# A change to a kernel

A Trainium2 kernel in raw Bass. Each change is traced through the code before it is run; then its result is given, and at the end why.

## The inputs

From the reference program:

~~~python
D_MODEL = 1024
BATCH = 1
SEQ = 512
DEPTH = 1
CTX_LEN = 256
GRID_W = 64
HEAD_DIM = 128
N_HEADS_GDN = 4
N_HEADS_RET = 4
W_GDN = N_HEADS_GDN * HEAD_DIM
W_RET = N_HEADS_RET * HEAD_DIM
MIX_WIDTH = W_GDN + W_RET
IN_COLS = 4 * W_GDN + 4 * N_HEADS_GDN + 4 * W_RET
CONV_K = 5
CHUNK = 64
D_FF = ((8 * D_MODEL + 3 * 256 - 1) // (3 * 256)) * 256
ROPE_THETA = 10000.0
ROPE_SEQ_PAIRS = 16
ROPE_ROW_PAIRS = 24
ROPE_COL_PAIRS = 24
HALF = HEAD_DIM // 2
NORM_EPS = 1e-6
DEPTH_2 = 2
D_CONV = D_MODEL
CONV_GROUPS = 8
SHORT_CONV_K = 3
D_RNN = D_MODEL
RNN_HEADS = 4
RNN_HEAD_DIM = D_RNN // RNN_HEADS
RNN_CONV_K = 4
LRU_C = 8.0
N_BRANCH = 2
D_FF_2 = 2816
D_IN = 3 * D_CONV + 2 * D_RNN + N_BRANCH * D_MODEL
SPLITS = (D_CONV, 2 * D_CONV, 3 * D_CONV, 3 * D_CONV + D_RNN, 3 * D_CONV + 2 * D_RNN)
ALPHA = (2.0 * DEPTH_2) ** 0.25
BETA = (8.0 * DEPTH_2) ** -0.25
LN_EPS = 1e-5
_drawn_inputs = setup_inputs
def setup_inputs(seed=0):
    out = dict(first_inputs(seed))
    for name, value in second_inputs(seed + 1).items():
        if name != "x":
            out[name + "_2"] = value
    return out
def setup_inputs(seed=0):
    import zlib
    import numpy as np
    out = dict(_drawn_inputs(seed))
    spreads = {}
    factors = {'gdn_norm_g': 3.252,
     'ret_norm_g': 2.932,
     'b_merge_2': 4.31,
     'rc_b_2': 3.503,
     'rg_b_2': 6.706}
    for name, (base, spread) in spreads.items():
        noise = np.random.default_rng([zlib.crc32(name.encode()), seed]).standard_normal(out[name].shape)
        drawn = base * np.exp(spread * noise) if base else spread * noise
        out[name] = jnp.asarray(drawn.astype(out[name].dtype))
    for name, factor in factors.items():
        out[name] = (out[name] * factor).astype(out[name].dtype)
    return out
~~~

## The kernel

This version passes the check below. Parts that the changes do not touch are left out, as marked.

~~~python
from contextlib import ExitStack, contextmanager
import numpy as np
import concourse.bass as bass
from concourse import mybir
F32 = mybir.dt.float32
F32R = mybir.dt.float32r
U8 = mybir.dt.uint8
ALU = mybir.AluOpType
ACT = mybir.ActivationFunctionType
P = 128
D = 1024
KT = D // P
CTX, LAT = 256, 512
TOK = CTX + LAT
H = 4
NC = TOK // P
NCC = CTX // P
FF = 2816
FT = FF // P
# ... lines 20 to 25 left out
HSCALE = float(P) ** -0.5
TILES = 8
SLOTS, RAW = 4, 2
N_PROJ = 7 * H + 1 + H
N_B1 = N_PROJ + KT + 2 * FT + FT
N_LAYER = 2 * 3 * FT + 3 * KT + 5 * H + 4 * KT + KT
N_CHUNKS = N_B1 + LAYERS * N_LAYER
N_STREAM = N_CHUNKS + SLOTS
assert N_LAYER % SLOTS == 0
ADA_M = 6 * KT
# ... lines 36 to 40 left out
    return _o - n
C_COND, C_ADAB, C_GMIX, C_GFFN = _cols(2 * KT), _cols(ADA_M), _cols(KT), _cols(KT)
C_CONV, C_GDNG, C_RETG, C_FING = _cols(12 * 5), _cols(1), _cols(1), _cols(KT)
C_DTB, C_ALOG, C_RETL = _cols(8), _cols(8), _cols(8)
C_UP, C_DOWN = _cols(1), _cols(1)
C_LAY = _o
L_SC, L_RC, L_RCB, L_RGB, L_BM, L_LNG, L_LNB, L_AP, L_C8, L_N8 = 0, 24, 56, 64, 80, 96, 120, 144, 152, 160
# ... lines 48 to 57 stand in the diff
    @property
    def now(self):
        return self.base + self.k
@contextmanager
def rounds(engine, count, *pers):
    starts = [(t.base, t.k) for t, _ in pers]
    with engine.Fori(0, count) as i:
        for t, n in pers:
            t.base, t.k = i * n + (t.base + t.k), 0
        yield i
        for t, n in pers:
            assert t.k == n, (t.k, n)
    for (t, n), (base, k) in zip(pers, starts):
        t.base, t.k = base, k + count * n
def f32(ap):
    return ap.bitcast(F32)
def build(nc, x_in, stream, ada, params, consts, masks, rope, out, upto=99):
    ctx = ExitStack()
    with ctx:
        base = 16512
        KB = 1024
# ... lines 79 to 81 left out
        acts = at("acts", 0, [P, 34, 2, LAT], F32R)
# ... lines 83 to 104 left out
        XO = 136 * KB
        X = at("X", XO, [P, KT, LAT])
        big = [at(f"big{i}", XO + i * 3104, [P, 776]) for i in range(5)]
        WO = XO + 16 * KB
        w_hi = at("w_hi", WO, [P, SLOTS, TILES, P], F32R)
        w_lo = at("w_lo", WO + 16 * KB, [P, SLOTS, TILES, P], F32R)
        raw = at("raw", WO + 32 * KB, [P, RAW, TILES, P])
        MO = WO + 40 * KB
        ident = at("ident", MO, [P, P])
        ones = at("ones", MO + 512, [P, P])
# ... lines 115 to 123 left out
        epsc = at("epsc", so + 64 + 8 * ADA_M + 192, [P, 8])
        to = (so + 64 + 8 * ADA_M + 224 + 31) // 32 * 32
        tmp = [at(f"tmp{i}", to + i * 2 * KB, [P, LAT]) for i in range(4)]
# ... lines 127 to 133 left out
        ps = [ctx.enter_context(nc.psum_tensor(f"ps{i}", [P, 512], F32)) for i in range(8)]
        pair = lambda j: (acts[:, j, 0, :], acts[:, j, 1, :])
        def sem(name):
            return ctx.enter_context(nc.semaphore(name))
# ... lines 138 to 156 left out
        s_done = sem("done")
        s_dve = sem("dve")
# ... lines 159 to 175 left out
        s_hg = sem("hg")
        s_hh = sem("hh")
        s_hhi = sem("hhi")
        s_hi = sem("hi")
        s_hid = sem("hid")
# ... lines 181 to 190 left out
        s_lo = sem("lo")
        s_m2 = sem("m2")
        s_merge = sem("merge")
        s_mg = sem("mg")
        s_mh = sem("mh")
        s_mlo = sem("mlo")
        s_mod = sem("mod")
        s_msq = sem("msq")
        s_na = [sem(f"na{d}") for d in range(2)]
        s_nwT = [sem(f"nwT{d}") for d in range(2)]
        s_out = sem("out")
        s_pre = sem("pre")
        s_pread = sem("pread")
        s_prm = sem("prm")
        s_prod = sem("prod")
        s_qadd = sem("qadd")
# ... lines 207 to 220 left out
        s_rv = sem("rv")
        s_sig = sem("sig")
        s_sil = sem("sil")
        s_silu = sem("silu")
        s_spa = sem("spa")
        s_sq = sem("sq")
        s_sqadd = sem("sqadd")
# ... lines 228 to 233 stand in the diff
        s_turned = sem("turned")
        s_var = sem("var")
        s_vn = [sem(f"vn{d}") for d in range(2)]
        s_vp = [sem(f"vp{d}") for d in range(2)]
        s_wT = [sem(f"wT{d}") for d in range(2)]
        s_xc = sem("xc")
        s_xcf = sem("xcf")
        s_xch = sem("xch")
        s_xhi = sem("xhi")
        s_xin = sem("xin")
        s_xlo = sem("xlo")
        s_xn = sem("xn")
        s_xr = sem("xr")
        s_xres = sem("xres")
        s_y = sem("y")
        s_ya = sem("ya")
        s_yaf = sem("yaf")
        s_yah = sem("yah")
        s_yb = sem("yb")
# ... lines 253 to 255 left out
        items = [(kind, h) for kind in ("k", "v", "rk", "rq", "q", "z", "rg") for h in range(H)] + [("ab", 0)]
        WHOLE, CONV, NORMED, ROPED = ("k", "v", "rk", "ab"), ("k", "v", "q"), ("k", "q"), ("rk", "rq")
        count = lambda kinds: [sum(k in kinds for k, _ in items[:i + 1]) for i in range(len(items))]
        n_aux, n_c, n_conv = count(NORMED + ROPED), count(CONV + ROPED), count(CONV)
        n_last_rope = max(i for i, (k, _) in enumerate(items) if k in ROPED)
        pbuf = lambda j: big[j % 2]
# ... lines 262 to 268 stand in the diff
        def _(sp):
            sp.dma_start(prm[:, :], params).then_inc(s_prm, 16)
            sp.dma_start(xin[:, :, :], x_in).then_inc(s_xin, 16)
            def load_ada(g):
                if g >= ADA_GROUPS:
                    sp.wait_ge(s_ada_done, ADA_GROUP * (g - ADA_GROUPS + 1))
# ... lines 275 to 280 left out
            sp.dma_start(tmp[3][:, :], consts[:, 5 * P:9 * P]).then_inc(s_rm4, 16)
            sp.dma_start(ident[:, :], consts[:, 0:P]).then_inc(s_cst, 16)
            sp.dma_start(ones[:, :], consts[:, P:2 * P]).then_inc(s_cst, 16)
# ... lines 284 to 287 left out
            def load_chunk(n, slot):
                sp.dma_start(raw[:, slot, :, :].rearrange("p k n -> p (k n)"),
                             stream[bass.ds(n, 1), :, :].rearrange("a p n -> (a p) n")).then_inc(s_raw[slot], 16)
# ... lines 291 to 296 left out
            with rounds(sp, body, (split, RAW)) as i:
                for s in range(RAW):
                    sp.wait_ge(s_lo, split.up())
                    load_chunk(i * RAW + RAW + s, s)
            for n in range(RAW + body * RAW, N_STREAM):
                sp.wait_ge(s_lo, split.up())
                load_chunk(n, n % RAW)
        @block.gpsimd
        def _(pool):
            hi = Tally()
            def low_part(slot):
                pool.wait_ge(s_hi, hi.up())
                nc.gpsimd.tensor_tensor(w_lo[:, slot, :, :], raw[:, slot % RAW, :, :],
                                        f32(w_hi[:, slot, :, :]), ALU.subtract).then_inc(s_lo, 1)
# ... lines 311 to 316 left out
        def _(pe):
            mm = nc.tensor.matmul
            slot = [0]
            n_hi, n_lo = Tally(), Tally()
            def chunk(outs):
                s = slot[0] % SLOTS
                slot[0] += 1
                pe.wait_ge(s_hi, n_hi.up())
                for k in range(TILES):
                    for o, xh, xl, start, stop in outs(k):
                        mm(o, w_hi[:, s, k, :], xh, start=start, stop=False, skip_group_check=True)
                        mm(o, w_hi[:, s, k, :], xl, start=False, stop=False, skip_group_check=True)
                pe.wait_ge(s_lo, n_lo.up())
                for k in range(TILES):
                    for o, xh, xl, start, stop in outs(k):
                        last = mm(o, w_lo[:, s, k, :], xh, start=False, stop=stop, skip_group_check=True)
                last.then_inc(s_done, 1)
# ... lines 334 to 345 left out
            mm(ps[1][:, :], ones[:, :], big[2][:, CTX:TOK], start=True, stop=True).then_inc(s_ss, 1)
            pe.wait_ge(s_mod, 1)
            for i, (kind, h) in enumerate(items + [(None, 0)] * 2):
# ... lines 349 to 361 left out
                if i >= 2:
                    kind, h = items[i - 2]
                    j = i - 2
                    if kind in NORMED + ROPED:
# ... lines 366 to 369 left out
                        src = cbuf(j) if kind in NORMED else pbuf(j)
# ... lines 371 to 387 left out
            for q in range(H):
# ... lines 389 to 392 left out
                for t in range(NC):
                    for kk in range(2):
# ... lines 395 to 397 left out
                        xh, xl = (h1[:, k, a, t * P:(t + 1) * P] for a in range(2))
# ... lines 399 to 409 left out
            for j, (src, c) in enumerate(turned):
# ... lines 411 to 414 left out
                src = {"k": kT, "v": vfm, "rk": rkT}[src]
# ... lines 416 to 551 left out
            for j in range(2 * H):
                if j == 0:
                    pe.wait_ge(s_go[0], 4)
                    pe.wait_ge(s_go[1], 4)
                if j >= 2:
                    pe.wait_ge(s_hread, j - 1)
                pe.wait_ge(s_hsq, j + 1)
# ... lines 559 to 586 stand in the diff
                        acts[:, 8 + k, 1, :] if isinstance(k, int) else acts[:, bass.ds(k + 8, 1), 1, :]
                    pe.wait_ge(s_hid, n_hid.up())
                    pe.wait_ge(s_hi, n_hi.up())
                    for i, m in enumerate(seq):
                        if a and i == 4:
                            pe.wait_ge(s_prod, n_prod.now + 2)
# ... lines 593 to 631 stand in the diff
                    if h == 0:
                        pe.wait_ge(s_ya, n_mix["ya"].now)
                    if h:
                        pe.wait_ge(s_gelu, n_mix["gate"].up(2))
                    for j in range(4):
                        chunk(x_outs(ps[j]))
                    if h:
                        pe.wait_ge(s_sig, n_mix["half"].up())
                    pe.wait_ge(s_xc, n_mix["xc"].up(2))
                    def gates(t):
                        g, m, k = t // 4, (t // 2) % 2, t % 2
                        return [(ps[4 + 2 * g + m][:, :], *pair(32 + k), k == 0, k == 1)]
                    chunk(gates)
                n_mix["gate"].up(2)
                n_mix["half"].up(1)
                banks_read = (n_mix["gate"].now, n_mix["half"].now)
                ready = n_mix["yb"].up(KT)
                with rounds(pe, 4, (n_hi, 8), (n_lo, 8), (n_mix["merge"], 2)):
                    for j in range(2):
                        if j == 0:
                            pe.wait_ge(s_ya, n_mix["ya"].now)
                            pe.wait_ge(s_yb, ready)
                            pe.wait_ge(s_gelu, banks_read[0])
                            pe.wait_ge(s_sig, banks_read[1])
                        pe.wait_ge(s_merge, n_mix["merge"].up())
                        b = 4 * j
                        chunk(lambda k: [(ps[b][:, :], *pair(8 + k), k == 0, k == KT - 1)])
# ... lines 659 to 669 stand in the diff
            A = nc.scalar.activation
            step = Tally()
            def link(ins):
                ins.then_inc(s_act, 1)
                act.wait_ge(s_act, step.up())
            slot = [0]
            loaded, used = [Tally(), Tally()], Tally()
            def hi_part():
                s = slot[0] % SLOTS
                slot[0] += 1
                act.wait_ge(s_raw[s % RAW], loaded[s % RAW].up(16))
                A(w_hi[:, s, :, :], raw[:, s % RAW, :, :], ACT.Copy).then_inc(s_hi, 1)
            def done():
                act.wait_ge(s_done, used.up())
                hi_part()
            chunks = lambda n: ((used, n), (loaded[0], 8 * n), (loaded[1], 8 * n))
# ... lines 686 to 688 left out
            for k in range(KT):
                if k >= 2:
                    act.wait_ge(s_sqadd, k - 1)
                A(big[k % 2][:, 0:TOK], xin[:, k, :], ACT.Square).then_inc(s_sq, 1)
# ... lines 693 to 695 left out
            A(big[3][:, CTX:TOK], ps[1][:, :], ACT.Sqrt, scale=1.0 / D, bias=epsc[:, 0:1]).then_inc(s_std0, 1)
# ... lines 697 to 702 left out
            for i in range(n + 2):
                if i < n:
# ... lines 705 to 727 left out
                    elif kind in ROPED:
# ... lines 729 to 733 left out
                        act.sem_inc(s_pread, 1)
                        act.sem_inc(s_aux_in, 1)
# ... lines 736 to 743 left out
                if 0 <= j < n and items[j][0] in CONV:
                    kind, h = items[j]
                    act.wait_ge(s_cdone, n_c[j])
                    dst, c = {"k": kT, "q": qT, "v": vfm}[kind], cbuf(j)
# ... lines 748 to 799 left out
            A(tok[:, 6, :], ps[7][:, 192:240], ACT.Exp).then_inc(s_eG, 1)
# ... lines 801 to 813 left out
            for s in range(NC):
                both = [(d, order[d][s], 4 * d, gt[d]) for d in range(2)]
                for d, c, b, t in both:
                    act.wait_ge(s_dm[d], s + 1)
                    A(t[0][:, :, :], t[0][:, :, :], ACT.Exp).then_inc(s_e[d], 1)
                    if c >= NCC:
                        if s > NCC:
                            act.wait_ge(s_god[d], s - NCC)
                        A(t[6][:, :, :].rearrange("p h n -> p (h n)"), ps[b][:, :], ACT.Exp).then_inc(s_eg[d], 1)
# ... lines 823 to 838 left out
                for d, c, b, t in both:
                    act.wait_ge(s_wT[d], s + 1)
                    A(t[7][:, :, :].rearrange("p h n -> p (h n)"), ps[b][:, :], ACT.Copy,
                      scale=-1.0).then_inc(s_nwT[d], 1)
# ... lines 843 to 846 left out
            act.dma_start(X[:, :, :], x_in[:, :, CTX:TOK]).then_inc(s_xres, 16)
            for j in range(2 * H):
                src = (ogdn if j < H else oret)[:, j % H, :]
                if j >= 2:
                    act.wait_ge(s_hss, j - 1)
                A(tmp[j % 2][:, :], src, ACT.Square).then_inc(s_hsq, 1)
# ... lines 853 to 856 left out
                if j < H:
                    A(tmp[2][:, :], a[:, :], ACT.Sqrt, scale=1.0 / P, bias=epsc[:, 0:1]).then_inc(s_hstd, 1)
                else:
                    A(tmp[2][:, :], b[:, :], ACT.Square, scale=1.0 / P).then_inc(s_hm2, 1)
                    act.wait_ge(s_hvar, j - H + 1)
                    A(tmp[2][:, :], tmp[2][:, :], ACT.Sqrt, bias=epsc[:, 0:1]).then_inc(s_hstd, 1)
# ... lines 863 to 883 stand in the diff
                      ACT.Copy).then_inc(s_xhi, 1)
            def ffn():
                with rounds(act, FT // 2, *chunks(4), (prod, 2)) as i:
                    for j in range(2):
                        done()
                        A(tmp[0][:, :], ps[2 * j][:, :], ACT.Silu).then_inc(s_silu, 1)
                        done()
                        act.wait_ge(s_prod, 2 + prod.up())
                        A(acts[:, bass.ds(i * 2 + (8 + j), 1), 0, :], tmp[1][:, :], ACT.Copy).then_inc(s_hh, 1)
# ... lines 893 to 913 stand in the diff
                    A(mt[0][:, 0:LAT], ps[b][:, :], ACT.Copy).then_inc(s_cs, 1)
                    done()
                    done()
                    act.wait_ge(s_yaf, yaf.up())
                    A(acts[:, 8 + f, 0, :], mt[3][:, 0:LAT], ACT.Copy).then_inc(s_yah, 1)
                def rows(h, j):
                    done()
                    A(mt[j][:, 3:LAT + 3], ps[j][:, :], ACT.Copy).then_inc(s_xr, 1)
                def split_rows():
                    for j in range(2):
                        act.wait_ge(s_xcf, xcf.up())
                        A(acts[:, 32 + j, 0, :], mt[2 + j][:, 0:LAT], ACT.Copy).then_inc(s_xch, 1)
                def split_h(h):
                    for j in range(2):
                        act.wait_ge(s_hg, hg.up())
                        A(acts[:, 16 + 2 * h + j, 0, :], mt[4 + j][:, 0:LAT], ACT.Copy).then_inc(s_ybh, 1)
                def roots():
                    act.wait_ge(s_m2, m2.up())
                    for j in range(2):
                        A(mt[8 + j][:, 0:LAT], mt[8 + j][:, 0:LAT], ACT.Sqrt).then_inc(s_root, 1)
                for h in range(H):
# ... lines 935 to 939 left out
                    for j in range(2):
# ... lines 941 to 943 left out
                        if h:
                            act.wait_ge(s_yb, yb.up())
                        A(mt[4 + j][:, 0:LAT], ps[2 + j][:, :], ACT.Gelu_apprx_tanh).then_inc(s_gelu, 1)
                    done()
                    for j in range(2):
                        f = 2 * h + j
                        A(mt[6 + j][:, 0:LAT], ps[4 + j][:, :], ACT.Sigmoid, bias=lay[:, L_RGB + f:L_RGB + f + 1])
                        last = A(mt[8 + j][:, 0:LAT], ps[6 + j][:, :], ACT.Sigmoid,
                                 bias=lay[:, L_RGB + KT + f:L_RGB + KT + f + 1])
                    last.then_inc(s_sig, 1)
                    act.wait_ge(s_sig, sig.up())
                    for j in range(2):
                        f = 2 * h + j
                        A(mt[10 + j][:, 0:LAT], mt[8 + j][:, 0:LAT], ACT.Exp, scale=lay[:, L_C8 + f:L_C8 + f + 1])
                        A(mt[12 + j][:, 0:LAT], mt[8 + j][:, 0:LAT], ACT.Tanh,
                          scale=lay[:, L_N8 + f:L_N8 + f + 1]).then_inc(s_ath, 1)
                roots()
                split_h(H - 1)
                yb.up(2)
                with rounds(act, 4, *chunks(8), (merge, 2)) as i:
                    for j in range(2):
                        b, m = 4 * j, i * 2 + j
                        done()
                        done()
                        A(tmp[0][:, :], ps[b + 1][:, :], ACT.Sigmoid,
                          bias=lay[:, bass.ds(m + L_BM, 1)]).then_inc(s_mg, 1)
                        done()
                        done()
                        A(tmp[1][:, :], ps[b + 3][:, :], ACT.Sigmoid,
# ... lines 973 to 983 stand in the diff
        def _(dve):
            V = nc.vector
            TT, TS, STT, CP = V.tensor_tensor, V.tensor_scalar, V.scalar_tensor_tensor, V.tensor_copy
            step = Tally()
            def link(ins):
                ins.then_inc(s_dve, 1)
                dve.wait_ge(s_dve, step.up())
            flat = lambda t: t[:, :, :].rearrange("p h n -> p (h n)")
            for j, v in ((0, EPS), (1, P * EPS), (2, 0.0), (3, 0.0), (4, LN_EPS)):
                last = V.memset(epsc[:, j:j + 1], v)
# ... lines 994 to 999 stand in the diff
            for k in range(KT):
                dve.wait_ge(s_sq, k + 1)
                if k == 0:
                    CP(acc[:, 0:TOK], big[0][:, 0:TOK]).then_inc(s_sqadd, 1)
                else:
                    dve.wait_ge(s_sqadd, k)
                    TT(acc[:, 0:TOK], acc[:, 0:TOK], big[k % 2][:, 0:TOK], ALU.add).then_inc(s_sqadd, 1)
            dve.wait_ge(s_sqadd, KT)
            dve.sem_inc(s_acc, 1)
            dve.wait_ge(s_prm, 16)
            dve.wait_ge(s_ada_done, ADA_M)
            link(TT(mod[:, :, :], ps[0][:, 0:2 * ADA_M].rearrange("p (m v) -> p m v", v=2),
                    prm[:, C_ADAB:C_ADAB + ADA_M].unsqueeze(2).to_broadcast([P, ADA_M, 2]), ALU.add))
# ... lines 1013 to 1017 left out
            dve.sem_inc(s_mod, 1)
            for k in range(KT):
# ... lines 1020 to 1022 left out
                TS(b[:, CTX:TOK], xin[:, k, CTX:TOK], coef[:, 0, k:k + 1], mod[:, k, 0:1], ALU.mult,
                   ALU.add).then_inc(s_hval, 1)
                dve.wait_ge(s_hhi, k + 1)
                TT(h1[:, k, 1, :], b[:, 0:TOK], f32(h1[:, k, 0, :]), ALU.subtract).then_inc(s_h1, 1)
            n = len(items)
            for i in range(n + 2):
                if i < n and items[i][0] in CONV + ROPED:
# ... lines 1030 to 1046 left out
                    else:
                        if n_c[i] == 2 * H + 1:
                            dve.wait_ge(s_rope, 16)
                        dst, o, m = (rkT, 0, TOK) if kind == "rk" else (rqT, 2 * TOK, LAT)
                        TT(dst[:, h, :], b[:, 0:m], rope_sb[:, o:o + m], ALU.mult).then_inc(s_cdone, 1)
# ... lines 1052 to 1054 left out
                if j >= 0 and items[j][0] in NORMED:
                    kind, h = items[j]
                    dst, m = (kT, TOK) if kind == "k" else (qT, LAT)
                    dve.wait_ge(s_aux_read, n_aux[j])
                    link(V.reciprocal(big[4][:, 0:m], big[4][:, 0:m]))
                    TT(dst[:, h, :], dst[:, h, :], big[4][:, 0:m], ALU.mult).then_inc(s_fin, 1)
                if j >= 0 and items[j][0] in ROPED:
# ... lines 1062 to 1064 left out
                    if kind == "rk":
                        TT(c[:, 0:CTX], ps[5][:, 0:CTX], rope_sb[:, TOK:TOK + CTX], ALU.mult)
                        TT(c[:, CTX:TOK], ps[4][:, :], rope_sb[:, TOK + CTX:2 * TOK], ALU.mult).then_inc(s_aux_read, 1)
                        dst, m = rkT, TOK
                    else:
                        TT(c[:, 0:LAT], ps[4][:, :], rope_sb[:, 2 * TOK + LAT:], ALU.mult).then_inc(s_aux_read, 1)
                        dst, m = rqT, LAT
                    dve.wait_ge(s_aux_read, n_aux[j])
                    TT(dst[:, h, :], dst[:, h, :], c[:, 0:m], ALU.add).then_inc(s_fin, 1)
# ... lines 1074 to 1120 left out
            for j, (src, c) in enumerate(turned):
                dve.wait_ge(s_turn, j + 1)
                dst = {"k": ktok, "v": vtok, "rk": rktok}[src]
# ... lines 1124 to 1157 left out
            def merge(dst, d, rows, lev, src):
# ... lines 1159 to 1216 left out
            for j in range(2 * H):
                src = (ogdn if j < H else oret)[:, j % H, :]
# ... lines 1219 to 1221 left out
                if j >= H:
                    dve.wait_ge(s_hm2, j - H + 1)
                    STT(tmp[2][:, :], a[:, :], 1.0 / P, tmp[2][:, :], ALU.mult, ALU.subtract).then_inc(s_hvar, 1)
                    dve.wait_ge(s_hvar, j - H + 1)
                    link(STT(src, b[:, :], -1.0 / P, src, ALU.mult, ALU.add))
                dve.wait_ge(s_hstd, j + 1)
                link(V.reciprocal(tmp[2][:, :], tmp[2][:, :]))
                link(TT(src, src, tmp[2][:, :], ALU.mult))
                dve.sem_inc(s_hread, 1)
                STT(tmp[3][:, :], src, gn, z, ALU.mult, ALU.mult).then_inc(s_yf, 1)
                dve.wait_ge(s_yf, j + 1)
# ... lines 1233 to 1239 stand in the diff
                for i, k in enumerate([*seq, None]):
                    if k is not None:
                        ready(i)
                        residual(k).then_inc(s_pre, 1)
                        pre.up()
                    if i == 1:
                        dve.wait_ge(s_sqx, sqx.up())
                        CP(q, tmp[0][:, :]).then_inc(s_qadd, 1)
                        qadd.up()
                    elif i > 1:
                        dve.wait_ge(s_sqx, sqx.up())
# ... lines 1251 to 1280 stand in the diff
                if i < KT - 1:
                    dve.wait_ge(s_out, out_t.up())
                else:
                    dve.wait_ge(s_done, done.up())
            def hidden():
                with rounds(dve, FT // 2, (done, 4), (silu, 2), (prod, 2), (hh, 2), (hid, 2)) as i:
                    for j in range(2):
                        dve.wait_ge(s_hid, hid.now)
                        dve.wait_ge(s_silu, silu.up())
                        dve.wait_ge(s_done, done.up(2))
                        TT(tmp[1][:, :], tmp[0][:, :], ps[2 * j + 1][:, :], ALU.mult).then_inc(s_prod, 1)
                        dve.wait_ge(s_prod, 2 + prod.up())
                        dve.wait_ge(s_hh, hh.up())
                        TT(acts[:, bass.ds(i * 2 + (8 + j), 1), 1, :], tmp[1][:, :],
                           f32(acts[:, bass.ds(i * 2 + (8 + j), 1), 0, :]), ALU.subtract).then_inc(s_hid, 1)
                        hid.up()
                done.up(FT - 1)
            def modulated(part):
                return lambda k: STT(X[:, k, :], ps[k][:, :], mod[:, KT * part + k, 0:1], X[:, k, :],
# ... lines 1300 to 1313 stand in the diff
                       (gelu, KT), (yaf, KT), (xcf, KT), (m2, H), (hg, KT), (merged, KT), (ya, KT), (mlo, KT), (hid, 44),
                       (xlo, 24), (step, LAYER_STEPS)]
            def scaled_x():
                dve.wait_ge(s_xlo, xlo.now)
                for k in range(KT):
                    last = TS(X[:, k, :], X[:, k, :], ALPHA, None, ALU.mult)
                last.then_inc(s_dve, 1)
                step.up()
            def ln(j):
                c = lambda base: (lambda k: lay[:, base + KT * j + k:base + KT * j + k + 1])
                return dict(g=c(L_LNG), b=c(L_LNB))
            half = lambda k: STT(X[:, k, :], ps[k][:, :], 0.5, X[:, k, :], ALU.mult, ALU.add)
            whole = lambda k: TT(X[:, k, :], X[:, k, :], ps[k][:, :], ALU.add)
            with rounds(dve, LAYERS, *tallies) as l:
# ... lines 1328 to 1334 left out
                for f in range(KT):
                    b = 3 * (f % 2)
                    dve.wait_ge(s_cs, cs.up())
                    dve.wait_ge(s_done, done.up(2))
# ... lines 1339 to 1343 left out
                    dve.wait_ge(s_done, done.up())
                    dve.wait_ge(s_ya, ya.now)
                    TT(mt[3][:, 0:LAT], y, ps[b + 2][:, :], ALU.mult).then_inc(s_yaf, 1)
                    dve.wait_ge(s_yaf, yaf.up())
                    dve.wait_ge(s_yah, yah.up())
                    TT(acts[:, 8 + f, 1, :], mt[3][:, 0:LAT], f32(acts[:, 8 + f, 0, :]), ALU.subtract).then_inc(s_ya, 1)
# ... lines 1350 to 1353 left out
                for h in range(H + 1):
# ... lines 1355 to 1377 left out
                    if h < H:
                        dve.wait_ge(s_xcf, xcf.now)
                        for j in range(2):
                            dve.wait_ge(s_xch, xch.up())
                            TT(acts[:, 32 + j, 1, :], mt[2 + j][:, 0:LAT], f32(acts[:, 32 + j, 0, :]),
                               ALU.subtract).then_inc(s_xc, 1)
                    if h:
                        dve.wait_ge(s_hg, hg.now)
                        for j in range(2):
                            p = 16 + 2 * (h - 1) + j
                            dve.wait_ge(s_ybh, ybh.up())
                            TT(acts[:, p, 1, :], mt[4 + j][:, 0:LAT], f32(acts[:, p, 0, :]),
                               ALU.subtract).then_inc(s_yb, 1)
                    if h < H:
                        dve.wait_ge(s_sig, sig.up())
# ... lines 1393 to 1402 left out
                        dve.wait_ge(s_m2, m2.up())
                done.up(5 * H)
                with rounds(dve, 4, (done, 8), (mg, 4), (merged, 2), (mh, 2), (mlo, 2), (step, 4)) as i:
                    for j in range(2):
# ... lines 1407 to 1410 left out
                        dve.wait_ge(s_done, done.up(4))
                        link(TT(tmp[1][:, :], tmp[1][:, :], ps[b + 2][:, :], ALU.mult))
                        dve.wait_ge(s_mlo, mlo.now)
                        TT(tmp[2][:, :], tmp[0][:, :], tmp[1][:, :], ALU.add).then_inc(s_merge, 1)
                        dve.wait_ge(s_merge, 2 + merged.up())
                        dve.wait_ge(s_mh, mh.up())
                        p = i * 2 + (24 + j)
                        TT(acts[:, bass.ds(p, 1), 1, :], tmp[2][:, :], f32(acts[:, bass.ds(p, 1), 0, :]),
                           ALU.subtract).then_inc(s_mlo, 1)
# ... lines 1420 to 1426 left out
def _tiles(w):
    k, m = w.shape
    return w.reshape(k // P, P, m // P, P).transpose(2, 1, 0, 3).reshape(m // P, P, -1)
# ... lines 1430 to 1433 left out
def _stream(a):
    out = np.zeros((N_STREAM, P, TILES * P), np.float32)
    at = [0]
    def put(chunks):
        n = len(chunks)
        out[at[0]:at[0] + n] = chunks
        at[0] += n
    def put_ffn(w1, w2):
        n = w1.shape[1] // 2
        put(np.stack([_tiles(w1[:, :n]), _tiles(w1[:, n:])], 1).reshape(2 * FT, P, -1))
        put(_rows(w2))
    w = a["w_in"][0]
    W = H * P
    for c in (W, 2 * W, 4 * W + 16 + W, 4 * W + 16, 0, 3 * W, 4 * W + 16 + 3 * W):
        put(_tiles(w[:, c:c + W]))
    gates = np.zeros((D, P), np.float32)
    gates[:, 0:16] = w[:, 4 * W:4 * W + 16]
# ... lines 1451 to 1457 stand in the diff
        b, c, v, xr, yr, ga, gb = (_tiles(a["w_in_2"][l][:, i * D:(i + 1) * D]) for i in range(7))
        put(np.stack([c, v, b], 1).reshape(3 * KT, P, -1))
        for h in range(H):
            put(xr[2 * h:2 * h + 2])
            put(yr[2 * h:2 * h + 2])
            g = a["rg_w_2"][l][:, h].reshape(2, 2, P, 2, P)
            put(g.transpose(2, 0, 3, 1, 4).reshape(1, P, -1))
        put(np.stack([_tiles(a["w_out_conv_2"][l]), ga, _tiles(a["w_out_rnn_2"][l]), gb], 1).reshape(4 * KT, P, -1))
        put(_tiles(a["w_o_2"][l]))
        put_ffn(a["ffn_w1_2"][l, 1], a["ffn_w2_2"][l, 1])
    assert at[0] == N_CHUNKS
    return out
def _params(a):
    p = np.zeros((P, C_W), np.float32)
    def put(at, v):
        p[:, at:at + v.shape[1]] = v
# ... lines 1474 to 1491 left out
def _constants():
# ... lines 1493 to 1498 left out
    row = np.broadcast_to(i[None, :] + 1.0, (P, P)).astype(np.float32)
# ... lines 1500 to 1517 left out
    scale = np.float32(HSCALE)
# ... lines 1519 to 1544 left out
~~~

## The check

Each version is built for the chip and then run in the instruction-level simulator with its race detector on. The run must end, and the outputs must be finite and agree with the reference within bounds. A version can fail by a data race, a semaphore race, a deadlock, NaN or inf, wrong values, a read of memory that it has not written, or a refusal by the build. The simulator fills memory that was never written with NaN and refuses most reads of bytes that still belong to an earlier tile.

## Change 1, to the kernel above

~~~diff
--- before.py
+++ after.py
@@ -48,10 +48,11 @@
 L_W = 168
 C_W = C_LAY + LAYERS * L_W
 LAYER_STEPS = 157
+DOWN = (4, 5, 6, 7, 0, 1, 2, 3)
 N_SP = NC * 8 + 8 + LAYERS * KT
 class Tally:
-    def __init__(self):
-        self.base, self.k = 0, 0
+    def __init__(self, start=0):
+        self.base, self.k = start, 0
     def up(self, n=1):
         self.k += n
         return self.base + self.k
@@ -228,6 +229,8 @@
         s_sqx = sem("sqx")
         s_ss = sem("ss")
         s_stat = sem("stat")
+        s_sum = sem("sum")
+        s_nm = sem("nm")
         s_std = sem("std")
         s_std0 = sem("std0")
         s_turn = sem("turn")
@@ -262,7 +265,6 @@
         cbuf = lambda j: big[2 + j % 2]
         turned = [(kind, c) for kind in ("k", "v", "rk") for c in range(NC)]
         order = (list(range(NC)), list(range(NCC))[::-1] + list(range(NCC, NC))[::-1])
-        DOWN = (4, 5, 6, 7, 0, 1, 2, 3)
         mats = tmp[3][:, :].rearrange("p (a n) -> p a n", a=4)
         block = ctx.enter_context(nc.Block())
         @block.sync
@@ -559,28 +561,54 @@
                 src = ogdn if j < H else oret
                 mm(ps[2 * (j % 2)][:, :], ones[:, :], tmp[j % 2][:, :], start=True, stop=True)
                 mm(ps[2 * (j % 2) + 1][:, :], ones[:, :], src[:, j % H, :], start=True, stop=True).then_inc(s_hss, 1)
-            n_pre, n_q, n_x, n_prod, n_hid = Tally(), Tally(), Tally(), Tally(), Tally()
+            n_pre, n_q, n_x, n_prod, n_hid = Tally(), Tally(), Tally(), Tally(), Tally(1)
             def x_outs(bank, wait=None):
                 return lambda k: [(bank[:, :], *pair(k), k == 0, k == KT - 1)]
-            def norm_sums(seq, mean=True):
-                for i, k in enumerate(seq):
-                    pe.wait_ge(s_pre, n_pre.up())
-                    if mean:
-                        mm(ps[seq[0]][:, :], ones[:, :], X[:, k, :], start=(i == 0), stop=(i == KT - 1),
-                           skip_group_check=True)
+            def opening(banks, ready, first=0):
+                slots = [(slot[0] + j) % SLOTS for j in range(SLOTS)]
+                slot[0] += SLOTS
+                pe.wait_ge(s_hi, n_hi.up(SLOTS))
+                pe.wait_ge(s_lo, n_lo.up(SLOTS))
+                def tile(j, k):
+                    xh, xl = pair(first + k)
+                    o, s = ps[banks[j]][:, :], slots[j]
+                    mm(o, w_hi[:, s, k, :], xh, start=(k == 0), stop=False, skip_group_check=True)
+                    mm(o, w_hi[:, s, k, :], xl, start=False, stop=False, skip_group_check=True)
+                    return mm(o, w_lo[:, s, k, :], xh, start=False, stop=(k == KT - 1), skip_group_check=True)
+                for k in range(KT - 2):
+                    ready()
+                    for j in range(SLOTS):
+                        tile(j, k)
+                for j in range(SLOTS):
+                    for k in (KT - 2, KT - 1):
+                        if j == 0:
+                            ready()
+                        last = tile(j, k)
+                    last.then_inc(s_done, 1)
+            def x_ready():
+                pe.wait_ge(s_xlo, n_x.up())
+            def normed(seq, product, mean=True):
+                for i in range(KT + 2):
+                    if i < KT:
+                        product(i, seq[i])
+                    if i >= 2:
+                        pe.wait_ge(s_pre, n_pre.up())
+                        if mean:
+                            last = mm(ps[seq[0]][:, :], ones[:, :], X[:, seq[i - 2], :], start=(i == 2),
+                                      stop=(i == KT + 1), skip_group_check=True)
+                if mean:
+                    last.then_inc(s_sum, 1)
                 pe.wait_ge(s_qadd, n_q.up(KT))
                 mm(ps[seq[1]][:, :], ones[:, :], tmp[2][:, :], start=True, stop=True).then_inc(s_stat, 1)
             def ffn(mean=True):
-                ready = n_x.up(KT)
-                with rounds(pe, FT // 2, (n_hi, 4), (n_lo, 4), (n_prod, 2)):
+                pe.wait_ge(s_prod, n_prod.up(2))
+                opening((0, 1, 2, 3), x_ready)
+                with rounds(pe, FT // 2 - 1, (n_hi, 4), (n_lo, 4), (n_prod, 2)):
                     for j in range(2):
-                        if j == 0:
-                            pe.wait_ge(s_xlo, ready)
                         pe.wait_ge(s_prod, n_prod.up())
                         chunk(x_outs(ps[2 * j]))
                         chunk(x_outs(ps[2 * j + 1]))
-                first = [True]
-                def down(k, seq, a, b, tiles=False):
+                def down(k, seq, a):
                     s = slot[0] % SLOTS
                     slot[0] += 1
                     hh, hl = acts[:, 8 + k, 0, :] if isinstance(k, int) else acts[:, bass.ds(k + 8, 1), 0, :], \
@@ -593,39 +621,57 @@
                         mm(ps[m][:, :], w_hi[:, s, m, :], hh, start=a, stop=False, skip_group_check=True)
                         mm(ps[m][:, :], w_hi[:, s, m, :], hl, start=False, stop=False, skip_group_check=True)
                     pe.wait_ge(s_lo, n_lo.up())
-                    for i, m in enumerate(seq):
-                        last = mm(ps[m][:, :], w_lo[:, s, m, :], hh, start=False, stop=b, skip_group_check=True)
-                        if b and i < KT - 1:
-                            last.then_inc(s_out, 1)
+                    for m in seq:
+                        last = mm(ps[m][:, :], w_lo[:, s, m, :], hh, start=False, stop=False, skip_group_check=True)
                     last.then_inc(s_done, 1)
                 seq = DOWN
-                down(0, seq, True, False)
-                down(1, seq, False, False)
+                down(0, seq, True)
+                down(1, seq, False)
                 with rounds(pe, 4, (n_hi, 4), (n_lo, 4), (n_hid, 4)) as i:
                     for j in range(4):
-                        down(i * 4 + (2 + j), seq, False, False)
-                for k in range(18, FT):
-                    down(k, seq, False, k == FT - 1)
-                norm_sums(seq, mean)
-            pe.wait_ge(s_y, KT)
-            for m in range(KT):
-                chunk(x_outs(ps[m]))
-            norm_sums(range(KT), mean=False)
+                        down(i * 4 + (2 + j), seq, False)
+                for k in range(18, FT - 2):
+                    down(k, seq, False)
+                slots = [(slot[0] + j) % SLOTS for j in range(2)]
+                slot[0] += 2
+                pe.wait_ge(s_hid, n_hid.up(2))
+                pe.wait_ge(s_hi, n_hi.up(2))
+                pe.wait_ge(s_lo, n_lo.up(2))
+                def product(i, m):
+                    for j, s in enumerate(slots):
+                        hh, hl = pair(8 + FT - 2 + j)
+                        mm(ps[m][:, :], w_hi[:, s, m, :], hh, start=False, stop=False, skip_group_check=True)
+                        mm(ps[m][:, :], w_hi[:, s, m, :], hl, start=False, stop=False, skip_group_check=True)
+                        last = mm(ps[m][:, :], w_lo[:, s, m, :], hh, start=False, stop=(j == 1),
+                                  skip_group_check=True)
+                    if i < KT - 1:
+                        last.then_inc(s_out, 1)
+                    else:
+                        last.then_inc(s_done, 2)
+                normed(seq, product, mean)
+            n_y = Tally()
+            def product(i, m):
+                if i == 0:
+                    opening(DOWN[:4], lambda: pe.wait_ge(s_y, n_y.up()))
+                elif i >= SLOTS:
+                    chunk(x_outs(ps[m]))
+            normed(DOWN, product, mean=False)
             ffn(mean=False)
             if upto < 5:
                 return
-            n_mix = {q: Tally() for q in ("ya", "xc", "yb", "merge", "half", "gate")}
+            n_mix = {q: Tally() for q in ("xc", "yb", "merge", "half", "gate")}
+            n_mix["ya"], n_mix["mlo"] = Tally(1), Tally(1)
             tallies = [(n_hi, N_LAYER), (n_lo, N_LAYER), (n_pre, 24), (n_q, 24), (n_x, 24), (n_prod, 44),
                        (n_hid, 44), (n_mix["ya"], KT), (n_mix["xc"], KT), (n_mix["yb"], KT),
-                       (n_mix["merge"], KT), (n_mix["half"], H), (n_mix["gate"], KT)]
+                       (n_mix["merge"], KT), (n_mix["half"], H), (n_mix["gate"], KT), (n_mix["mlo"], KT)]
             with rounds(pe, LAYERS, *tallies):
                 ffn()
-                pe.wait_ge(s_xlo, n_x.up(KT))
-                for f in range(KT):
+                opening((0, 1, 2, 3), x_ready)
+                for f in range(1, KT):
                     b = 3 * (f % 2)
                     if f >= 2:
                         pe.wait_ge(s_ya, n_mix["ya"].up())
-                    for j in range(3):
+                    for j in range(f == 1, 3):
                         chunk(x_outs(ps[b + j]))
                 n_mix["ya"].up(2)
                 for h in range(H):
@@ -659,11 +705,13 @@
                         chunk(x_outs(ps[b + 1]))
                         chunk(lambda k: [(ps[b + 2][:, :], *pair(16 + k), k == 0, k == KT - 1)])
                         chunk(x_outs(ps[b + 3]))
-                pe.wait_ge(s_merge, n_mix["merge"].now + 2)
-                pe.wait_ge(s_mlo, n_mix["merge"].now)
-                for m in range(KT):
-                    chunk(lambda k: [(ps[m][:, :], *pair(24 + k), k == 0, k == KT - 1)])
-                norm_sums(range(KT))
+                pe.wait_ge(s_merge, n_mix["merge"].now + 1)
+                def product(i, m):
+                    if i == 0:
+                        opening((0, 1, 2, 3), lambda: pe.wait_ge(s_mlo, n_mix["mlo"].up()), first=24)
+                    elif i >= SLOTS:
+                        chunk(lambda k: [(ps[m][:, :], *pair(24 + k), k == 0, k == KT - 1)])
+                normed(range(KT), product)
                 ffn()
         @block.scalar
         def _(act):
@@ -863,21 +911,29 @@
                 act.wait_ge(s_yf, j + 1)
                 A(acts[:, j, 0, :], tmp[3][:, :], ACT.Copy).then_inc(s_yh, 1)
             pre, qadd, xn = Tally(), Tally(), Tally()
-            stat, var, prod = Tally(), Tally(), Tally()
-            def norm(seq, mean=True, keep=False):
+            stat, var, prod, nm = Tally(), Tally(), Tally(), Tally()
+            def norm(seq, mean=True, keep=False, chunks_behind=0):
+                A(epsc[:, 7:8], epsc[:, 0:1], ACT.Ln)
                 for i, k in enumerate(seq):
+                    if not chunks_behind:
+                        done()
                     act.wait_ge(s_pre, pre.up())
                     if i >= 2:
                         act.wait_ge(s_qadd, qadd.up())
                     A(tmp[i % 2][:, :], X[:, k, :], ACT.Square).then_inc(s_sqx, 1)
                 qadd.up(2)
+                for _ in range(chunks_behind):
+                    done()
+                if mean:
+                    act.wait_ge(s_nm, nm.up())
+                    A(tmp[0][:, :], tmp[3][:, :], ACT.Square).then_inc(s_msq, 1)
                 act.wait_ge(s_stat, stat.up())
                 if mean:
-                    A(tmp[0][:, :], ps[seq[0]][:, :], ACT.Square, scale=1.0 / D).then_inc(s_msq, 1)
                     act.wait_ge(s_var, var.up())
-                    A(tmp[1][:, :], tmp[1][:, :], ACT.Sqrt, bias=epsc[:, 4:5]).then_inc(s_std, 1)
+                    link(A(tmp[1][:, :], tmp[1][:, :], ACT.Ln, bias=epsc[:, 4:5]))
                 else:
-                    A(tmp[1][:, :], ps[seq[1]][:, :], ACT.Sqrt, scale=1.0 / D, bias=epsc[:, 0:1]).then_inc(s_std, 1)
+                    link(A(tmp[1][:, :], ps[seq[1]][:, :], ACT.Ln, scale=1.0 / D, bias=epsc[:, 0:1]))
+                A(tmp[1][:, :], tmp[1][:, :], ACT.Exp, scale=-0.5).then_inc(s_std, 1)
                 for k in range(KT):
                     act.wait_ge(s_xn, xn.up())
                     A(acts[:, k, 0, :], (tmp[2 + k % 2][:, :] if keep else X[:, k, :]),
@@ -893,21 +949,18 @@
                 with rounds(act, FT // SLOTS, *chunks(SLOTS)):
                     for _ in range(SLOTS):
                         done()
-                for _ in range(FT % SLOTS):
-                    done()
-            for m in range(KT):
-                done()
-            norm(range(KT), mean=False, keep=True)
+            assert FT % SLOTS == 2
+            norm(DOWN, mean=False, keep=True)
             ffn()
-            norm(DOWN, mean=False)
+            norm(DOWN, mean=False, chunks_behind=2)
             if upto < 5:
                 return
             yaf, xcf, sig, m2, hg, yb, merge = (Tally() for _ in range(7))
-            tallies = [*chunks(N_LAYER), (pre, 24), (qadd, 24), (xn, 24), (stat, 3), (var, 3), (prod, 44),
-                       (yaf, KT), (xcf, KT), (sig, H), (m2, H), (hg, KT), (yb, KT), (merge, KT)]
+            tallies = [*chunks(N_LAYER), (pre, 24), (qadd, 24), (xn, 24), (stat, 3), (var, 3), (nm, 3), (prod, 44),
+                       (yaf, KT), (xcf, KT), (sig, H), (m2, H), (hg, KT), (yb, KT), (merge, KT), (step, 3)]
             with rounds(act, LAYERS, *tallies):
                 ffn()
-                norm(DOWN)
+                norm(DOWN, chunks_behind=2)
                 for f in range(KT):
                     b = 3 * (f % 2)
                     done()
@@ -973,11 +1026,9 @@
                           bias=lay[:, bass.ds(m + (L_BM + KT), 1)]).then_inc(s_mg, 1)
                         act.wait_ge(s_merge, 2 + merge.up())
                         A(acts[:, bass.ds(m + 24, 1), 0, :], tmp[2][:, :], ACT.Copy).then_inc(s_mh, 1)
-                for _ in range(KT):
-                    done()
                 norm(range(KT))
                 ffn()
-                norm(DOWN)
+                norm(DOWN, chunks_behind=2)
             act.dma_start(out, X[:, :, :]).then_inc(s_res, 16)
             act.wait_ge(s_res, 16)
         @block.vector
@@ -994,6 +1045,8 @@
             last.then_inc(s_eps, 1)
             dve.sem_inc(s_prod, 2)
             dve.sem_inc(s_merge, 2)
+            for free in (s_hid, s_ya, s_mlo):
+                dve.sem_inc(free, 1)
             dve.wait_ge(s_cst, 64)
             link(CP(lmask[:, :, :].rearrange("p a n -> p (a n)"), masks_in[:, :]))
             acc = big[2]
@@ -1233,7 +1286,8 @@
                 dve.wait_ge(s_yh, j + 1)
                 TT(acts[:, j, 1, :], tmp[3][:, :], f32(acts[:, j, 0, :]), ALU.subtract).then_inc(s_y, 1)
             done, sqx, stat, msq = Tally(), Tally(), Tally(), Tally()
-            std, xhi, silu, hh, out_t, prod, pre, qadd, xn, var, hid, xlo = (Tally() for _ in range(12))
+            std, xhi, silu, hh, out_t, prod, pre, qadd, xn, var, xlo = (Tally() for _ in range(11))
+            hid = Tally(1)
             def norm(seq, residual, ready, mean=True, g=None, b=None, keep=False):
                 q = tmp[2][:, :]
                 dve.wait_ge(s_dve, step.now)
@@ -1251,30 +1305,42 @@
                         dve.wait_ge(s_qadd, qadd.now)
                         TT(q, q, tmp[(i - 1) % 2][:, :], ALU.add).then_inc(s_qadd, 1)
                         qadd.up()
+                r, nm = tmp[1][:, :], tmp[3][:, :]
+                if mean:
+                    dve.wait_ge(s_sum, msq.now + 1)
+                    TS(nm, ps[seq[0]][:, :], -1.0 / D, None, ALU.mult).then_inc(s_nm, 1)
                 dve.wait_ge(s_stat, stat.up())
-                mb = ps[seq[0]][:, :]
                 if mean:
                     dve.wait_ge(s_msq, msq.up())
                     STT(tmp[1][:, :], ps[seq[1]][:, :], 1.0 / D, tmp[0][:, :], ALU.mult, ALU.subtract).then_inc(s_var, 1)
                     var.up()
                 dve.wait_ge(s_std, std.up())
+                dve.wait_ge(s_pre, pre.now)
                 if mean:
                     dve.wait_ge(s_var, var.now)
-                link(V.reciprocal(tmp[1][:, :], tmp[1][:, :]))
-                dve.wait_ge(s_pre, pre.now)
-                for k in range(KT):
-                    if keep and k:
-                        dve.wait_ge(s_xlo, xlo.now)
-                    dst = tmp[2 + k % 2][:, :] if keep else X[:, k, :]
-                    src = X[:, k, :]
-                    if mean:
-                        link(STT(X[:, k, :], mb, -1.0 / D, X[:, k, :], ALU.mult, ALU.add))
-                    link(TT(dst, src, tmp[1][:, :], ALU.mult))
-                    TS(dst, dst, g(k), b(k) if b else None, ALU.mult, *([ALU.add] if b else [])).then_inc(s_xn, 1)
-                    dve.wait_ge(s_xn, xn.up())
-                    dve.wait_ge(s_xhi, xhi.up())
-                    TT(acts[:, k, 1, :], dst, f32(acts[:, k, 0, :]), ALU.subtract).then_inc(s_xlo, 1)
-                    xlo.up()
+                    link(TT(nm, nm, r, ALU.mult))
+                row = lambda k: tmp[2 + k % 2][:, :] if keep else X[:, k, :]
+                for k in range(KT + 1):
+                    if k < KT:
+                        if keep and k > 1:
+                            dve.wait_ge(s_xlo, xlo.now)
+                        last = TT(row(k), X[:, k, :], r, ALU.mult)
+                    if k:
+                        if k < KT:
+                            last.then_inc(s_dve, 1)
+                        dve.wait_ge(s_xn, xn.now)
+                        dve.wait_ge(s_xhi, xhi.up())
+                        TT(acts[:, k - 1, 1, :], row(k - 1), f32(acts[:, k - 1, 0, :]), ALU.subtract).then_inc(s_xlo, 1)
+                        xlo.up()
+                    if k < KT:
+                        if k == 0:
+                            last.then_inc(s_dve, 1)
+                        dve.wait_ge(s_dve, step.up())
+                        if mean:
+                            link(TT(row(k), row(k), nm, ALU.add))
+                        TS(row(k), row(k), g(k), b(k) if b else None, ALU.mult,
+                           *([ALU.add] if b else [])).then_inc(s_xn, 1)
+                        xn.up()
             def chunk_ready(_):
                 dve.wait_ge(s_done, done.up())
             def down_ready(i):
@@ -1300,14 +1366,15 @@
                                      ALU.mult, ALU.add)
             done.up(N_PROJ)
             dve.wait_ge(s_xres, 16)
-            norm(range(KT), modulated(2), chunk_ready, mean=False, keep=True,
+            norm(DOWN, modulated(2), chunk_ready, mean=False, keep=True,
                  g=lambda k: coef[:, 2, k:k + 1], b=lambda k: mod[:, 3 * KT + k, 0:1])
             hidden()
             norm(DOWN, modulated(5), down_ready, mean=False, g=lambda k: prm[:, C_FING + k:C_FING + k + 1])
             if upto < 5:
                 return
             cs, yah, xr, xch, ybh, sig, ath, root, mg, mh, gelu = (Tally() for _ in range(11))
-            yaf, xcf, m2, hg, merged, ya, mlo = (Tally() for _ in range(7))
+            yaf, xcf, m2, hg, merged = (Tally() for _ in range(5))
+            ya, mlo = Tally(1), Tally(1)
             tallies = [(done, N_LAYER), (sqx, 24), (stat, 3), (msq, 3), (std, 3), (xhi, 24), (silu, 44), (hh, 44),
                        (out_t, 14), (prod, 44), (pre, 24), (qadd, 24), (xn, 24), (var, 3), (cs, KT), (yah, KT),
                        (xr, KT), (xch, KT), (ybh, KT), (sig, H), (ath, KT), (root, KT), (mg, 2 * KT), (mh, KT),
@@ -1451,7 +1518,7 @@
     put(_tiles(gates))
     rv = w[:, 4 * W + 16 + 2 * W:4 * W + 16 + 3 * W]
     put(rv.reshape(4, 2, P, W).transpose(0, 2, 1, 3).reshape(4, P, -1))
-    put(_tiles(a["w_out"][0]))
+    put(_tiles(a["w_out"][0])[list(DOWN)])
     put_ffn(a["w_ffn_in"][0], a["w_ffn_out"][0])
     for l in range(LAYERS):
         put_ffn(a["ffn_w1_2"][l, 0], a["ffn_w2_2"][l, 0])
~~~

### Trace

1. The hunks in order.
- `DOWN` moves to module level; `Tally` gains a start value; new semaphores `s_sum`, `s_nm`.
- PE: `n_hid` starts at 1; new `opening` (four slots, four banks, waits per k); `normed` interleaves products with the sum matmuls; `down` loses its stop path; the last two down chunks become `product`, ending in `then_inc(s_done, 2)`; the out-projection runs in `DOWN` order.
- PE mixer: `ya` and `mlo` tallies start at 1; `opening((0, 1, 2, 3), x_ready)`; `s_merge` wait goes from now+2 to now+1.
- ACT `norm`: a dummy `Ln` into `epsc[:, 7:8]`; `done()` moves inside; Square of `tmp[3]`; Ln then Exp replaces Sqrt.
- DVE: one pre-increment each of `s_hid`, `s_ya`, `s_mlo`; `nm` in `tmp[3]`; the row loop is pipelined; the reciprocal goes.
- Host: `w_out` tiles permuted by `DOWN`.

2. Do the shifted tallies agree? `s_hid` holds 1, then k+2 after hidden row k. PE `down(0)` waits `n_hid.up()` = 2 against a start of 1, previously 1 against 0: exact in both. The product waits 1+22 = 23, all rows. `s_ya`: at f=2 PE waits 2, meaning DVE finished f=0 on banks 0 to 2. `s_mlo`: the k-th `ready()` waits 2+k, row 24+k. DVE's `ya`, `mlo`, `hid` start at 1 as well. The increments of `ya` and `mlo` on DVE lie in omitted lines.

3. Does `LAYER_STEPS = 157` still hold? Old mean norm: one link for the reciprocal plus 8×2 = 17. New: `link(TT(nm, nm, r))`, 8 `step.up()` and 8 links = 17. ACT's `(step, 3)` matches one link per norm, three norms. `n_x`: three openings of 8 = 24. `n_prod`: 2+20 = 22 per ffn, 44. The asserts in `rounds` hold.

4. Can `opening` get four slots at once? It waits `n_hi.up(4)`, chunks n to n+3. ACT issues the hi part of chunk c+4 in the `done()` of chunk c (`N_STREAM = N_CHUNKS + SLOTS`), so `done()` of n-1 must have run. First norm: eight `done()` inside the loop, the last before the eighth Square. After down: ACT ffn does 22+20 calls, and `chunks_behind=2` adds two, which need `s_done` +2 from `product(7)`. PE reaches that after waits on `s_pre` 1 to 5 only, and those follow `s_out`. No cycle. Slot phase: the rounds body uses four slots, so it stays periodic.

5. `s_done` jumping by 2: ACT waits base+21 and base+22, both met by the single jump. DVE `done.up(FT - 1)` then `done.up()` gives base+22. In the old code base+22 was the last down chunk too. One increment alone meets each wait, since the value before is base+20.

6. PSUM reuse in `normed`, DOWN order. At i=2 PE waits `s_pre` 1, the residual that read `ps[4]`, then starts the sum in `ps[4]` with start=True. Banks of the other open groups are different banks. `ps[seq[1]]` = `ps[5]` is overwritten after `s_qadd` 8, and PE has waited `s_pre` 8 at i=9. For the out-projection, i=0 produces banks 4 to 7 from chunks permuted to tiles 4,5,6,7, and i=4..7 gives m = 0..3 with tiles 0..3: the host order matches. DVE's i-th `chunk_ready` pairs with `seq[i]`.

7. The opening of ffn on banks 0 to 3. After the `range(KT)` norm, `ps[0]` is read by `TS(nm, ps[seq[0]]...)` and `ps[1]` by the `s_var` STT. The first matmul follows `x_ready`, `s_xlo` from DVE, which had waited `s_var`, and `s_std` which derives from `s_msq` and `s_nm`. Closed. `n_prod.up(2)` = 2 is the pre-increment; the first round then waits 3, the product of j=0 that read `ps[1]`. Previously trip 0 waited 1 and 2, trip 1 waited 3 and 4, so the numbers are kept.

8. First out-projection, banks 4 to 7 after `s_y` 1 only. The head-norm loop uses `ps[2*(j%2)]` and the next bank, 0 to 3. Those are rewritten at i=4, after the opening waited `s_y` 8. Earlier readers of banks 4 to 7 precede `s_go`; those lines are left out.

9. `pe.wait_ge(s_merge, now + 1)`. `s_merge` starts at 2 and merge m makes it 3+m. With now = 8 the wait is 9, merge m=6, j=0, banks 0 to 3. That frees the opening's banks. Banks 4 to 7 are written at i=4, after `s_mlo` 9, which follows merge 7. Closed.

10. `nm` in `tmp[3]`. Writer: DVE TS after `s_sum`; `msq.now + 1` counts 1, 2, 3 per mean norm. Reader: ACT Square after `s_nm`, writing `tmp[0]`; its previous reader is the add for i=7 and `tmp[1]`'s the add for i=8. ACT waited `s_qadd` only up to 6 and skips two with `qadd.up(2)`. Is `tmp[0]` free? DVE waits `s_qadd` 7 before the eighth add, so the seventh add, which read `tmp[0]`, is complete before `s_nm` is raised. Closed. The in-place `TT(nm, nm, r)` follows `s_std`, after ACT's Square completed (`s_msq`, `s_var`), and after the TS by the same chain. Earlier users of `tmp[3]` (keep rows, `mats`) ended long before; mean and keep never coincide.

11. Row loop with keep=True. k=0 writes `tmp[2]` after `s_stat`, when PE has read it. k=1 writes `tmp[3]`; its last reader was the `s_y` 8 subtract, ordered through `s_done`. k=2: `xlo.now` = 1, so row 0's subtract is complete, and `s_xhi` 1 was waited at k=1; `tmp[2]` is free. k=7 waits 6, row 5. k=8: waits `s_xn` 8, `s_xhi` 8, subtracts row 7. `s_dve` is raised once per trip and waited before the next increment. ACT overwrites `acts[:, k, 0]` after `s_xn`, later than all PE reads via `s_stat`.

12. Arithmetic: (x·r + (−mean·r))·g + b, with r = exp(−0.5·ln(var+eps)), and var = E[x²] − (−mean)². Correct. `hidden` writes `tmp[1]` after the last read of `r`, which was waited through `s_dve`.

13. The dummy `A(epsc[:, 7:8], epsc[:, 0:1], ACT.Ln)`. It reads column 0, memset by DVE and already used as bias by ACT. It has no `then_inc`, and each norm writes column 7 again. Are two such writes ordered? Between them ACT runs `link` on a later Ln, waiting on `s_act`. The Trainium skill page "PSUM — Partial Sum Buffer" states the ScalarE queue is strict FIFO and that engine-attached updates fire on completion; the linked instruction was queued after the dummy, so the wait covers it. Column 7 is never read in the printed lines.

14. Weighing. No certain fault appeared: tallies, slots and banks agree. The riskiest new access is the opening onto banks 0 to 3 under `pe.wait_ge(s_merge, n_mix["merge"].now + 1)`, closed by the value 9 belonging to merge 6. The residual risks are the unsignalled write to `epsc[:, 7:8]` and counts in omitted lines. The version is expected to pass.

Verdict before the run: it passes the check (chance of passing: 66 in 100).

### Result

The version passed the check.

## Why change 1 passed

A near version failed with a data race:

~~~text
PsumBankConflict: PSUM bank conflict (core 0): Activation READ(ps4) and the earlier DVE READ(ps4) both use PSUM bank 4, partitions 0-31, and nothing orders them: the earlier instruction is DVE instruction #831 and engine Activation is only synchronized with DVE instructions through #830.
Prior Instruction I-11574 : DVE TensorScalarPtr wait:S[stat]>=R[DVE_tmp_11571] out=[dt.float32@tmp3_97_set:[[512, 128], [1, 512]]] in=[dt.float32@ps4_set:[[512, 128], [1, 512]], -0.0009765625] op0=AluOpType.mult reverse0=False op1=AluOpType.bypass reverse1=False apply_transpose=False is_tensor_scalar_addr=False is_scalar_tensor_tensor=False is_tensor_tensor_scan=False negate_second_output=False 
[cut]
~~~

From that version to this one (the hunks that bear on the fault; 3 others are left out):

~~~diff
--- before.py
+++ after.py
@@ -593,6 +595,8 @@
                         pe.wait_ge(s_pre, n_pre.up())
                         if mean:
-                            mm(ps[seq[0]][:, :], ones[:, :], X[:, seq[i - 2], :], start=(i == 2),
-                               stop=(i == KT + 1), skip_group_check=True)
+                            last = mm(ps[seq[0]][:, :], ones[:, :], X[:, seq[i - 2], :], start=(i == 2),
+                                      stop=(i == KT + 1), skip_group_check=True)
+                if mean:
+                    last.then_inc(s_sum, 1)
                 pe.wait_ge(s_qadd, n_q.up(KT))
                 mm(ps[seq[1]][:, :], ones[:, :], tmp[2][:, :], start=True, stop=True).then_inc(s_stat, 1)
@@ -921,7 +925,9 @@
                 for _ in range(chunks_behind):
                     done()
+                if mean:
+                    act.wait_ge(s_nm, nm.up())
+                    A(tmp[0][:, :], tmp[3][:, :], ACT.Square).then_inc(s_msq, 1)
                 act.wait_ge(s_stat, stat.up())
                 if mean:
-                    A(tmp[0][:, :], ps[seq[0]][:, :], ACT.Square, scale=1.0 / D).then_inc(s_msq, 1)
                     act.wait_ge(s_var, var.up())
                     link(A(tmp[1][:, :], tmp[1][:, :], ACT.Ln, bias=epsc[:, 4:5]))
@@ -1300,8 +1306,10 @@
                         TT(q, q, tmp[(i - 1) % 2][:, :], ALU.add).then_inc(s_qadd, 1)
                         qadd.up()
-                dve.wait_ge(s_stat, stat.up())
                 r, nm = tmp[1][:, :], tmp[3][:, :]
                 if mean:
-                    TS(nm, ps[seq[0]][:, :], -1.0 / D, None, ALU.mult)
+                    dve.wait_ge(s_sum, msq.now + 1)
+                    TS(nm, ps[seq[0]][:, :], -1.0 / D, None, ALU.mult).then_inc(s_nm, 1)
+                dve.wait_ge(s_stat, stat.up())
+                if mean:
                     dve.wait_ge(s_msq, msq.up())
                     STT(tmp[1][:, :], ps[seq[1]][:, :], 1.0 / D, tmp[0][:, :], ALU.mult, ALU.subtract).then_inc(s_var, 1)
~~~

The weakest place is `ps[seq[0]]`, the bank of the mean sum, which is `ps[4]` under `DOWN`. In the near version DVE's `TS(nm, ps[seq[0]][:, :], -1.0 / D, ...)` and ACT's `A(tmp[0][:, :], ps[seq[0]][:, :], ACT.Square, scale=1.0 / D)` each waited only on `s_stat`, so both could read the bank together.

The message prints the TS: wait on `stat`, input `ps4`, output `tmp3`, scalar -0.0009765625 = -1/1024. The Activation read is likely that Square. The rule is in the Trainium skill, "PSUM — Partial Sum Buffer": two engines on one bank and quadrant collide, reads against reads included. The message agrees. In the kernel before the change the Square was safe because DVE read `mb` only after `dve.wait_ge(s_msq, msq.up())`.

In this version DVE is the bank's only reader in a mean norm. ACT waits `act.wait_ge(s_nm, nm.up())` and squares `tmp[3]` in SBUF, and (−mean)² equals mean². The TS now stands ahead of the `s_stat` wait, so `dve.wait_ge(s_sum, msq.now + 1)` orders it after the last sum matmul. PE's next write goes to `ps[seq[1]]`, another bank. The pass is a simulator result; the chip was not run.

The trace in hindsight. Step 10 came closest: it followed `s_sum`, `s_nm` and `tmp[3]`, but never asked whether two engines read `ps[seq[0]]`, and step 14 ranked the `s_merge` wait as riskiest instead.

Step 4 is false in "ACT ffn does 22+20 calls": 11 trips with four `done()` each give 44, plus 20, plus the two of `chunks_behind`, 66 = 3·FT.

Step 2 (the DVE `ya` and `mlo` counts) and step 8 (earlier readers of banks 4 to 7) rested on left-out lines. The pass settles those and the unsignalled write to `epsc[:, 7:8]` for the simulator only.

To carry over. When a change adds or moves a PSUM read, list every engine that reads that bank and find the semaphore between them. A shared wait on the producer does not order two readers.
